# A change to a kernel

A Trainium2 kernel in raw Bass. Each change is traced through the code before it is run; then its result is given, and at the end why.

## The inputs

From the reference program:

~~~python
D_MODEL = 1024
BATCH = 1
SEQ = 512
DEPTH = 1
N_META = 16
EPS = 1e-6
ROPE_THETA = 10000.0
GLA_HEADS = 4
GLA_DK = 64
GLA_DV = 128
GLA_LOWRANK = 16
GLA_GATE_NORM = 16.0
GLA_CHUNK = 64
DSA_HEADS = 8
DSA_HD = 64
IDX_HEADS = 8
IDX_HD = 64
TOPK_MAX = 256
Q_BLOCK = 128
D_FF = 2816
GLA_WIDTH = GLA_HEADS * GLA_DV
DSA_WIDTH = DSA_HEADS * DSA_HD
MIX_WIDTH = GLA_WIDTH + DSA_WIDTH
IN_SIZES = (GLA_HEADS * GLA_DK, GLA_HEADS * GLA_DK, GLA_WIDTH, GLA_WIDTH, GLA_LOWRANK,
            DSA_WIDTH, DSA_WIDTH, DSA_WIDTH, IDX_HEADS * IDX_HD, IDX_HD, IDX_HEADS)
IN_COLS = sum(IN_SIZES)
kernel_name = "hymba_gla_dsa_macaron"
_drawn_inputs = setup_inputs
def setup_inputs(seed: int = 0) -> dict:
    key = jax.random.key(seed)
    ks = jax.random.split(key, 20)
    f32 = jnp.float32
    def w(k, shape, fan_in):
        return jax.random.normal(k, shape, f32) * (fan_in ** -0.5)
    def gain(k, shape):
        return 1.0 + 0.02 * jax.random.normal(k, shape, f32)
    return {
        "x": jax.random.normal(ks[0], (BATCH, SEQ, D_MODEL), f32),
        "meta_tokens": jax.random.normal(ks[1], (N_META, D_MODEL), f32),
        "ffn1_norm": gain(ks[2], (DEPTH, D_MODEL)),
        "ffn1_w_gate": w(ks[3], (DEPTH, D_MODEL, D_FF), D_MODEL),
        "ffn1_w_up": w(ks[4], (DEPTH, D_MODEL, D_FF), D_MODEL),
        "ffn1_w_down": w(ks[5], (DEPTH, D_FF, D_MODEL), D_FF),
        "mix_norm": gain(ks[6], (DEPTH, D_MODEL)),
        "w_in": w(ks[7], (DEPTH, D_MODEL, IN_COLS), D_MODEL),
        "gla_w_a2": w(ks[8], (DEPTH, GLA_LOWRANK, GLA_HEADS * GLA_DK), GLA_LOWRANK),
        "gla_b_a": 0.01 * jax.random.normal(ks[9], (DEPTH, GLA_HEADS * GLA_DK), f32),
        "gla_head_norm": gain(ks[10], (DEPTH, GLA_DV)),
        "w_out": w(ks[11], (DEPTH, MIX_WIDTH, D_MODEL), MIX_WIDTH),
        "ffn2_norm": gain(ks[12], (DEPTH, D_MODEL)),
        "ffn2_w_gate": w(ks[13], (DEPTH, D_MODEL, D_FF), D_MODEL),
        "ffn2_w_up": w(ks[14], (DEPTH, D_MODEL, D_FF), D_MODEL),
        "ffn2_w_down": w(ks[15], (DEPTH, D_FF, D_MODEL), D_FF),
        "final_norm": gain(ks[16], (D_MODEL,)),
    }
def setup_inputs(seed=0):
    import zlib
    import numpy as np
    out = dict(_drawn_inputs(seed))
    spreads = {}
    factors = {'ffn1_norm': 4.279,
     'mix_norm': 2.689,
     'gla_b_a': 8.0,
     'gla_head_norm': 6.431,
     'ffn2_norm': 7.825,
     'final_norm': 2.857}
    for name, (base, spread) in spreads.items():
        noise = np.random.default_rng([zlib.crc32(name.encode()), seed]).standard_normal(out[name].shape)
        drawn = base * np.exp(spread * noise) if base else spread * noise
        out[name] = __import__('jax').numpy.asarray(drawn.astype(out[name].dtype))
    for name, factor in factors.items():
        out[name] = (out[name] * factor).astype(out[name].dtype)
    return out
~~~

## The kernel

This version passes the check below. Parts that the changes do not touch are left out, as marked.

~~~python
import math
from contextlib import ExitStack
import concourse.bass as bass
from concourse import mybir
F32 = mybir.dt.float32
F32R = mybir.dt.float32r
U8 = mybir.dt.uint8
ALU = mybir.AluOpType
ACT = mybir.ActivationFunctionType
AX_X = mybir.AxisListType.X
P = 128
D = 1024
KT = D // P
META, SEQ = 16, 512
TOK = META + SEQ
HALF = TOK // 2
# ... lines 17 to 19 left out
GLA_HEADS, DK, DV = 4, 64, 128
HD = 64
HEADS = 8
TOPK = min(256, SEQ // 4)
# ... lines 24 to 29 left out
GROUPS = [(0, 8), (8, 8), (16, FT - 16)]
FFN_UNITS = 2 * FT + KT * len(GROUPS)
C_GQK, C_GV, C_GR, C_GA, C_DQK, C_DV, C_IQ, C_IK = 0, 512, 1024, 1536, 1552, 2576, 3088, 3600
N_GA, N_IKW, G_COL = 16, HD + HEADS, 96
M_IQ, M_IKW, M_GV, M_DQK, M_DV, M_GQK, M_GR, MIX_UNITS = 0, 4, 5, 9, 17, 21, 25, 29
N_DQK = 8
U_FFN1 = 0
U_MIX = U_FFN1 + FFN_UNITS
# ... lines 38 to 40 left out
BLK = [(0, TOPK)] + [(TOPK + 100 * i, 100) for i in range((TOK - TOPK) // 100)]
SEEN = [s + n for s, n in BLK]
MASK_AT = [sum(SEEN[:b]) for b in range(len(BLK))]
WIN = [(w, min(P, TOK - w)) for w in range(0, TOK, P)]
# ... lines 45 to 48 left out
RC_BLK = [4, 5, 6, 7, 8]
OUT_HALVES = [(4, 2), (4, 3), (4, 0), (4, 1), (0, 0), (0, 1), (0, 2), (0, 3)]
# ... lines 51 to 62 left out
def build(nc, x, meta, ffn1, ffn2, mix_norm, w_in, w_a2, b_a, head_norm, w_out, final_norm,
          cos_t, sin_t, out):
    ctx = ExitStack()
    with ctx:
        def sb(name, shape, dt=F32, scope=ctx):
            return scope.enter_context(nc.sbuf_tensor(name, shape, dt))
        def sem(name):
            return ctx.enter_context(nc.semaphore(name))
        ps = ctx.enter_context(nc.psum_tensor("ps", [P, 8, 512], F32))
# ... lines 72 to 81 left out
        ident = sb("ident", [P, P])
# ... lines 83 to 88 left out
        scrap = sb("scrap", [P, 1])
        n_orow = len(WIN) * GLA_HEADS
        pick = sb("pick", [P, 2 * n_orow - 1])
        ffn_scope = ExitStack()
        ah = sb("ah", [P, KT, TOK], F32R, ffn_scope)
        al = sb("al", [P, KT, TOK], F32R, ffn_scope)
        xin = sb("xin", [P, 5, D], F32, ffn_scope)
        ffn_scope.close()
        pja = sb("pja", [P, 8, TOK])
# ... lines 98 to 104 stand in the diff
        ikga = sb("ikga", [P, 2, TOK])
        ik, ga = ikga[:, 0, :], ikga[:, 1, :]
        gb = sb("gb", [P, 2, TOK])
        tri = sb("tri", [P, P])
        lvm = sb("lvm", [P, len(LEVELS), P], U8)
        S = t1[:, 0:GLA_HEADS * DV].rearrange("p (g n) -> p g n", g=GLA_HEADS)
        small = sb("small", [P, 112])
        rcol = small[:, 0:10]
        iwt = small[:, 16:48]
        orow = t0[0:len(WIN) * GLA_HEADS, 0:P]
        rout = small[:, 76:80]
        top8 = [small[:, 96:104], small[:, 104:112]]
        elast = small[:, 56:66]
        wa2 = sb("wa2", [N_GA, 2, P])
        iqs, iq_lo = ah, al[:, 0:4, :]
        index_scope = ExitStack()
        iks = sb("iks", [P, 2, TOK], F32R, index_scope)
        index_scope.close()
        gla_scope = ExitStack()
        xa = sb("xa", [P, 2, TOK], F32, gla_scope)
        xb = sb("xb", [P, 2, TOK], F32, gla_scope)
        gv = sb("gv", [P, 5, 512], F32, gla_scope)
        gla_scope.close()
# ... lines 128 to 137 stand in the diff
        oT = dv[:, :, :].rearrange("p c n -> p (c n)")[:, 0:4 * TOK].rearrange("p (a n) -> p a n", a=4)
        nba = small[:, 48:50]
        def at_win(w):
            width = WIN[w][1]
# ... lines 142 to 165 left out
        tok_turned, tok_kept, v_kept = sem("tok_turned"), sem("tok_kept"), sem("v_kept")
# ... lines 167 to 169 left out
        z_done, gate_neg, gate_abs, gate_exp, gate_ln, gate_g, gate_cum = (
            sem("z_done"), sem("gate_neg"), sem("gate_abs"), sem("gate_exp"), sem("gate_ln"), sem("gate_g"),
            sem("gate_cum"))
        zq_zero, picked = sem("zq_zero"), sem("picked")
        gqk_scaled, lv_diff, lv_exp, lv_x, lv_mm, at_done = (
            sem("gqk_scaled"), sem("lv_diff"), sem("lv_exp"), sem("lv_x"), sem("lv_mm"), sem("at_done"))
        kd_turned, kd_kept, s_mm, s_new, o_mm = (
            sem("kd_turned"), sem("kd_kept"), sem("s_mm"), sem("s_new"), sem("o_mm"))
        o_sq, o_sum, o_var, o_inv, o_rstd, gr_kept, gr_silu, o_spread, m_hi, m_lo = (
            sem("o_sq"), sem("o_sum"), sem("o_var"), sem("o_inv"), sem("o_rstd"), sem("gr_kept"),
# ... lines 180 to 187 stand in the diff
        g_hi, g_lo = sem("g_hi"), sem("g_lo")
        o_gated, o_normed, tri_done, nba_done = sem("o_gated"), sem("o_normed"), sem("tri_done"), sem("nba_done")
        at_act, h_early, out_even, sq2_done = sem("at_act"), sem("h_early"), sem("out_even"), sem("sq2_done")
# ... lines 191 to 203 left out
        def keep_x(eng, n):
            c, w = x_cols(n)
            eng.wait_ge(x_turned, n + 1)
            src = ps[:, n % 8, 0:4 * w].rearrange("p (k n) -> p k n", k=4)
            dst = h[:, 4 * (n % 2):4 * (n % 2) + 4, c:c + w]
            if n % 2 == 1:
                eng.activation(dst, src, ACT.Copy).then_inc(x_kept_act, 1)
            else:
                eng.tensor_copy(dst, src).then_inc(x_kept, 1)
        x_kept_act, sq0_done = sem("x_kept_act"), sem("sq0_done")
        def keep_y(eng, half):
            eng.wait_ge(rstd_done, 4)
            for t in range(4):
                eng.wait_ge(y_turned, 4 * half + t + 1)
                src, dst = ps[:, 4 * half + t, :], xin[:, t, 512 * half:512 * half + 512]
                if half:
                    eng.activation(dst, src, ACT.Copy, scale=rout[:, t:t + 1]).then_inc(y_kept_act, 1)
                else:
                    eng.tensor_scalar(dst, src, rout[:, t:t + 1], None, ALU.mult).then_inc(y_kept, 1)
# ... lines 223 to 254 left out
        def pe_mixer(pe, product, product_k, norm_product):
            for m in range(5):
# ... lines 257 to 260 left out
                rows = G_COL + N_GA if m == M_IKW else P
# ... lines 262 to 280 left out
            def out_mm(n, k, dd, c):
                k0, pair = OUT_HALVES[n]
# ... lines 283 to 338 left out
            for n, (b, hd) in enumerate(INDEX):
                q = index_pair(n)
                if n == 0:
                    pe.wait_ge(v_kept, 1)
# ... lines 343 to 347 left out
                else:
                    if n == 3:
                        pe.wait_ge(v_kept, 2)
                    pe.wait_ge(relu_done, n - 2)
                s, w = BLK[b]
                for a, (k0, kn) in enumerate(key_parts(b)):
                    kn = max(kn, 256)
# ... lines 355 to 376 left out
            for q in range(4):
                v_unit(M_DV, q, BLK)
            def fill_step(n):
                m, k = divmod(n, KT)
                u = U_MIX + FILL_UNITS[m]
                if k == 0:
                    pe.wait_ge(w_split, u + RING + 1)
                    if m == 0:
                        pe.wait_ge(v_kept, 4)
                    else:
                        fill_kept(pe, m - 1)
# ... lines 388 to 400 stand in the diff
                if t >= 2:
                    turn_free(pe, t - 2)
                for c in range(b + 1):
                    sc, wc = BLK[c]
# ... lines 405 to 429 stand in the diff
                    pe.wait_ge(w_split, u + RING + 1)
                for k in range(k0, k1):
                    mm = product_k(u % RING, 6, P, xh, xl, k, KT, k, 1)
                if k1 == KT:
                    mm.then_inc(w_used, 1)
            pe.wait_ge(q_roped, 8)
            pe.wait_ge(pj_kept, 5 + N_DQK)
# ... lines 437 to 464 stand in the diff
                                          kdx[:, t, w * P:(w + 1) * P], ident[:, :])
                mm.then_inc(kd_turned, 1)
            n = 0
            for g in range(NLV):
# ... lines 469 to 471 left out
                else:
                    if g == 1:
                        gate_steps(2, 4, KT)
                        turn_kd(0)
                        turn_kd(1)
                    elif g == 2:
                        pe.wait_ge(gr_kept, 3)
                        gate_steps(3, 0, 4)
                    elif g == 3:
                        gate_steps(3, 4, KT)
# ... lines 482 to 484 left out
                        out_step(0, g - 4)
                    pe.wait_ge(lv_x, 3 * g)
                    if g == 2:
# ... lines 488 to 497 stand in the diff
                        s, width = WIN[w]
                        if g == 0:
                            for hd in range(GLA_HEADS):
# ... lines 501 to 511 left out
            pe.wait_ge(at_done, AT_DVE)
# ... lines 513 to 556 left out
            pe.wait_ge(o_gated, 2 * len(WIN))
# ... lines 558 to 580 left out
        def key_parts(b):
            n = SEEN[b]
            return [(0, n)] if n <= 512 else [(0, HALF), (HALF, n - HALF)]
        def key_view(ap, b):
            return ap if SEEN[b] <= 512 else halves(ap)
        def key_psum(b, w, bank):
            return ps[0:w, bank, 0:SEEN[b]] if SEEN[b] <= 512 else ps[0:w, bank:bank + 2, 0:HALF]
        o_square = [xb, gq]
        ATT_ORDER = [4, 3, 2, 1, 0]
        N_ATT = HEADS * len(BLK)
        def att_step(n):
# ... lines 592 to 598 stand in the diff
            if n_head % HEADS == 3 and n_head > HEADS:
                TURNS.append((False, n_head // HEADS - 1))
        TURNS.append((False, len(BLK) - 1))
        FILL_UNITS = [M_GQK, M_GQK + 1, M_GQK + 2, M_GQK + 3, M_GR, M_GR + 1]
        def fill_kept(eng, m):
            if m < 4:
                eng.wait_ge(gqk_scaled, m + 1)
            else:
                eng.wait_ge(gr_kept, m - 3)
        def by_dve(n):
            return n % 2 == 0
        def probs_kept(eng, n):
            eng.wait_ge(pt_dve if by_dve(n) else pt_act, n // 2 + 1)
        def turn_free(eng, t):
            is_head, n = TURNS[t]
# ... lines 614 to 620 stand in the diff
            eng.wait_ge(p_turned, n + 1)
            if n >= 3:
                eng.wait_ge(pv_done, n - 2)
            src, dst = ps[:, 4 + t % 2, 0:(b + 1) * w], pt[:, n % 3, 0:(b + 1) * w]
            if by_dve(n):
                eng.tensor_copy(dst, src).then_inc(pt_dve, 1)
            else:
                eng.activation(dst, src, ACT.Copy).then_inc(pt_act, 1)
# ... lines 629 to 635 stand in the diff
                act.activation(halves(dst), ps[0:rows, bank:bank + 2, 0:HALF], ACT.Copy).then_inc(pj_kept, 1)
            def keep_v(dst, m0, blocks, cols, first):
                act.wait_ge(w_used, U_MIX + m0 + 3 + RING + 1)
# ... lines 639 to 647 stand in the diff
                if m == 1:
                    root(1)
                if m < 4:
                    keep(2 * m, iq[:, m, :], P, U_MIX + m)
                elif m == 4:
                    keep(0, ik[0:HD, :], HD, U_MIX + m)
            for m in range(4):
                act.wait_ge(rope_done, m + 1)
                for e in range(2):
                    rows = slice(HD * e, HD * (e + 1))
                    act.activation(iqs[rows, 2 * m + e, :], iq[rows, m, :], ACT.Copy).then_inc(iq_his, 1)
            hi(U_MIX + M_GV + 2)
            act.wait_ge(rope_done, 5)
            act.activation(iks[0:HD, 0, :], ik[0:HD, :], ACT.Copy).then_inc(ik_his, 1)
# ... lines 662 to 674 left out
            for t in range(2):
                act.wait_ge(z_done, t + 1)
                z = ps[:, 4 + 2 * t:6 + 2 * t, 0:HALF]
                act.activation(halves(t01[:, t, :]), z, ACT.Relu, scale=-1.0, bias=nba[:, t:t + 1]).then_inc(gate_neg, 1)
                act.activation(halves(gb[:, t, :]), z, ACT.Abs, bias=ba[:, t:t + 1]).then_inc(gate_abs, 1)
            hi(u + 2)
            hi(u + 3)
            for r in range(N_DQK):
                if r >= 2:
                    hi(u + r + 2)
                keep(2 * (r % 4), pjb[:, r, :], P, u + r)
                if r == 1:
                    act.wait_ge(gate_abs, 2)
                    act.activation(gb[:, :, :], gb[:, :, :], ACT.Exp, scale=-1.0).then_inc(gate_exp, 1)
                if r == 2:
                    act.wait_ge(gate_exp, 1)
# ... lines 691 to 697 stand in the diff
            def probs(n):
# ... lines 699 to 729 stand in the diff
                    n = steps_before(g) + k
                    g4, c = GLA_HEADS * len(ws), ws[0] * GLA_HEADS * P
                    act.wait_ge(lv_mm, n + 1)
                    for m in range(P // (2 * b)):
                        rows = slice(2 * b * m, 2 * b * m + b)
                        src = ps[rows, lv_bank(n), 0:g4 * P // 2].rearrange("p (g m b) -> p g m b", g=g4, b=b)
                        dst = AT[rows, c:c + g4 * P].rearrange("p (g m a b) -> p g m a b", g=g4, a=2, b=b)
                        last = act.activation(dst[:, :, m, 1, :], src[:, :, m, :], ACT.Copy)
                    last.then_inc(at_act, 1)
            def kd_keep(c):
                act.wait_ge(kd_turned, c + 1)
                act.activation(kdt[:, 2 * c:2 * c + 2, :, :], ps[:, c, :].rearrange(
                    "p (w t n) -> p w t n", w=2, t=2), ACT.Copy).then_inc(kd_kept, 1)
# ... lines 743 to 745 left out
            for g in range(2, NLV):
# ... lines 747 to 749 left out
                if g == 5:
                    act.activation(qe, gb[:, :, :], ACT.Exp, scale=-1.0 / GATE_NORM).then_inc(qe_exp, 1)
                    act.activation(elast.rearrange("p (t w) -> p t w", t=2)[:, :, 0:FULL_WIN],
                                   gb[:, :, P - 1:FULL_WIN * P:P], ACT.Exp, scale=-1.0 / GATE_NORM).then_inc(el_exp, 1)
# ... lines 754 to 756 left out
            act.wait_ge(at_done, AT_DVE)
# ... lines 758 to 772 left out
            for hd in range(GLA_HEADS):
                act.wait_ge(o_normed, hd + 1)
                act.activation(ah[:, 4 + hd, META:TOK], oT[:, hd, META:TOK], ACT.Copy).then_inc(g_hi, 1)
            hi(U_OUT + 7)
            for d in range(KT):
# ... lines 778 to 782 left out
                act.activation(t01[:, d % 2, META:TOK], h[:, d, META:TOK], ACT.Square).then_inc(sq2_done, 1)
        def dve_mixer(dve, prep, prep_lo):
            dve.wait_ge(rstd_done, 2)
            dve.wait_ge(mix_loaded, 48)
            dve.tensor_tensor(cosr, cosr, rstd[:, :], ALU.mult).then_inc(tables_done, 1)
            dve.tensor_tensor(sinr, sinr, rstd[:, :], ALU.mult).then_inc(tables_done, 1)
# ... lines 789 to 817 left out
            for hd in range(HEADS):
                m, e = divmod(hd, 2)
                rows = slice(HD * e, HD * (e + 1))
                dve.wait_ge(iq_his, hd + 1)
                dve.tensor_tensor(iq_lo[rows, m, :], iq[rows, m, :], iqs[rows, hd, :].bitcast(F32),
                                  ALU.subtract).then_inc(iq_los, 1)
            dve.wait_ge(w_used, U_MIX + M_GV + 3 + RING + 1)
            for b in range(2, len(WIN)):
                n = WIN[b][1]
                dve.tensor_scalar(gv[0:n, b, :], ps[0:n, V_BANKS[M_GV][b], :], rcol[0:n, RC_WIN[b]:RC_WIN[b] + 1], None,
                                  ALU.mult).then_inc(v_kept_dve, 1)
            for n, (b, hd) in enumerate(INDEX):
# ... lines 830 to 834 left out
                if hd == 0:
                    dve.tensor_scalar(sc, r, weight, None, ALU.mult).then_inc(acc_done, 1)
                else:
                    dve.wait_ge(acc_done, n - 1)
                    dve.scalar_tensor_tensor(out=sc, in0=r, scalar=weight, in1=sc, op0=ALU.mult,
                                             op1=ALU.add).then_inc(acc_done, 1)
            dve.wait_ge(acc_done, 32)
            for b in range(len(BLK)):
# ... lines 843 to 846 left out
                else:
                    dve.tensor_tensor(own, own, tri[0:w, 0:w], ALU.add).then_inc(tri_done, 1)
# ... lines 849 to 865 left out
            def select_end(pair):
                for c, top, sc in blocks(pair):
                    dve.wait_ge(top_taken, 2 * (pair + 1) * rounds + c + 1)
                    dve.tensor_scalar(sc, sc, TAKEN * 0.5, NEG, ALU.is_gt, ALU.mult).then_inc(mask_done, 1)
            for pair in range(2):
                with dve.Fori(0, rounds // 4) as i:
                    for j in range(4):
                        select(pair, j, i)
                select_end(pair)
            dve.wait_ge(mask_done, 5)
            dve.wait_ge(lv_step, 5 * len(LEVELS))
            def masked(n):
                b, hd, s, w = att_step(n)
# ... lines 879 to 900 stand in the diff
                dst = pja[:, 4 + m, :] if m < 4 else gr[(m - 4) // 2][:, m % 2, :]
                dve.wait_ge(w_used, U_MIX + unit + RING + 1)
                dve.scalar_tensor_tensor(out=halves(dst), in0=ps[:, bank:bank + 2, 0:HALF],
                                         scalar=DK ** -0.5 if m < 2 else 1.0, in1=halves(rstd[:, :]), op0=ALU.mult,
                                         op1=ALU.mult).then_inc(gqk_scaled if m < 4 else gr_kept, 1)
            def gate_work(n):
                if n == 1:
                    dve.wait_ge(gate_ln, 1)
                    dve.wait_ge(gate_neg, 2)
                    dve.tensor_tensor(t01[:, :, :], t01[:, :, :], gb[:, :, :], ALU.add).then_inc(gate_g, 1)
                elif 2 <= n < 2 + 2 * len(WIN):
                    t, (s, w) = (n - 2) // len(WIN), WIN[(n - 2) % len(WIN)]
                    dve.wait_ge(gate_g, 1)
                    dve.tensor_tensor_scan(gb[:, t, s:s + w], ones[:, 0:w], t01[:, t, s:s + w], 0.0, ALU.mult,
                                           ALU.add).then_inc(gate_cum, 1)
                elif 12 <= n < 16:
                    e, z = n % 2, zq[(n - 12) // 2]
                    dve.wait_ge(gate_cum, 2 * len(WIN))
                    dve.memset(z[64 * (1 - e):64 * (1 - e) + DK, :, e, :], 0.0).then_inc(zq_zero, 1)
                elif n == 25:
                    for t in range(2):
                        b3 = gb[:, t, 0:FULL_WIN * P].rearrange("p (w n) -> p w n", n=P)
                        x3 = kdx[:, t, :].rearrange("p (w n) -> p w n", n=P)
                        dve.tensor_tensor(x3, b3[:, :, P - 1:P].broadcast_to([P, FULL_WIN, P]), b3,
                                          ALU.subtract).then_inc(kd_diff, 1)
                elif n == 28:
                    dve.wait_ge(kd_exp, 1)
                    dve.wait_ge(gqk_scaled, 4)
                    for t in range(2):
                        dve.tensor_tensor(kdx[:, t, :], kdx[:, t, :], gk[:, t, 0:FULL_WIN * P],
                                          ALU.mult).then_inc(kd_ready, 1)
            def level_diff(g):
                if g >= 3:
                    dve.wait_ge(lv_mm, steps_before(g - 1))
                b5, x5 = lv_ap(gb, g), lv_ap(xbuf[g % 2], g)
                s = LEVELS[g - 1]
                ref = b5[:, :, :, 0, s - 1:s].broadcast_to([P, 2, b5.shape[2], s])
# ... lines 938 to 966 stand in the diff
                x5, k5, q5 = lv_ap(xbuf[g % 2], g), lv_ap(gk, g), lv_ap(gq, g)
                m, b = x5.shape[2], LEVELS[g - 1]
                for e in range(2):
                    rows = slice(64 * e, 64 * e + DK)
                    z = zq[g % 2][rows, :, e, 0:m * b].rearrange("p t (m b) -> p t m b", b=b)
                    dve.tensor_tensor(z, x5[rows, :, :, 1, :], q5[rows, :, :, 1, :], ALU.mult).then_inc(lv_x, 1)
                dve.tensor_tensor(x5[:, :, :, 0, :], x5[:, :, :, 0, :], k5[:, :, :, 0, :], ALU.mult).then_inc(lv_x, 1)
            def level_take(g):
                for k, ws in enumerate(lv_steps(g)):
# ... lines 976 to 979 left out
                    if g == 0:
                        src = ps[0:width, bank:bank + 2, 0:2 * width].rearrange("p e (t n) -> p t e n", t=2)
                        sel = ident[0:width, 0:width].unsqueeze(1).unsqueeze(1).broadcast_to([width, 2, 2, width])
                        dve.tensor_tensor(at_win(w), src, sel, ALU.mult).then_inc(at_done, 1)
                    else:
                        b, g4 = LEVELS[g - 1], GLA_HEADS * len(ws)
                        dve.wait_ge(at_done, n)
                        src = ps[0:width, bank, 0:g4 * width // 2].rearrange("p (g m b) -> p g m b", g=g4, b=b)
# ... lines 988 to 991 left out
                        dve.copy_predicated(dst[:, :, :, 1, :], sel, src).then_inc(at_done, 1)
            level_take(0)
            for g in range(1, NLV):
# ... lines 995 to 1001 left out
                if g == 5:
                    dve.wait_ge(qe_exp, 1)
                    dve.tensor_tensor(qe, qe, gq, ALU.mult).then_inc(qe_ready, 1)
# ... lines 1005 to 1008 left out
            def add_early(d):
                dve.wait_ge(w_used, U_OUT + (d - 4) // 2 + RING + 1)
                part = h[:, d, META:TOK]
                dve.tensor_tensor(part, ps[:, EARLY_BANK[d], :], part, ALU.add).then_inc(h_early, 1)
# ... lines 1013 to 1082 left out
        def _(sp):
# ... lines 1084 to 1100 left out
            def ffn_loads(weights, u0):
                _, w_gate, w_up, w_down = weights
# ... lines 1103 to 1183 left out
        def _(pool):
            pool.sem_inc(w_split, RING)
            pool.memset(ident[:, :], 0.0).then_inc(c_zero, 1)
# ... lines 1187 to 1193 left out
            def lo(u, i=None):
                slot = u % RING
                pool.wait_ge(w_hi, at(i, RING, u + 1))
                pool.tensor_tensor(wl[:, slot, :], raw[:, slot, :], wh[:, slot, :].bitcast(F32),
                                   ALU.subtract).then_inc(w_split, 1)
# ... lines 1199 to 1211 left out
            for n, s in enumerate(LEVELS):
# ... lines 1213 to 1230 left out
                                   channel_multiplier=-1).then_inc(lv_step, 1)
                steps += 1
                pool.wait_ge(lv_step, steps)
                pool.tensor_copy(lvm[:, n, :], scratch).then_inc(lv_step, 1)
# ... lines 1235 to 1241 stand in the diff
            for n in range(8):
                lo(U_MIX + M_DQK + 3 + n)
                pool.wait_ge(swapped[5 + n], 64)
                s = sw[:, n % 4, :]
                pool.tensor_tensor(s, s, sinr, ALU.mult).then_inc(q_sin, 1)
                pool.tensor_tensor(pjb[:, n, :], pjb[:, n, :], cosr, ALU.mult).then_inc(q_cos, 1)
                pool.wait_ge(q_sin, n + 1)
                pool.wait_ge(q_cos, n + 1)
                pool.tensor_tensor(pjb[:, n, :], pjb[:, n, :], s, ALU.add).then_inc(q_roped, 1)
            lo(U_MIX + M_DV + 3)
# ... lines 1252 to 1261 left out
        def _(act):
            def hi(u, i=None):
                slot = u % RING
                if u == U_MIX + M_IKW:
                    act.wait_ge(ikw_loaded, 16)
                if i is None and u >= U_END:
                    return
                act.wait_ge(w_in_slot[slot], at(i, 16, 16 * (u // RING + 1)))
                act.wait_ge(w_used, at(i, RING, u + 1))
                act.activation(wh[:, slot, :], raw[:, slot, :], ACT.Copy).then_inc(w_hi, 1)
            def prep_hi(norm, d, h_count):
                act.wait_ge(h_done, h_count + 1)
                tk = tokens_of(norm)
                act.activation(xh[:, d, tk], h[:, d, tk], ACT.Copy, scale=gains[:, norm, d:d + 1]).then_inc(x_hi, 1)
# ... lines 1276 to 1279 left out
            def ffn(u0, number, norm):
# ... lines 1281 to 1284 left out
                for f0, cnt in GROUPS:
# ... lines 1286 to 1293 left out
                    first = 1 if f0 == 0 else 0
# ... lines 1295 to 1303 left out
                    last = f0 == GROUPS[-1][0]
                    for d in range(KT):
# ... lines 1306 to 1308 left out
                        elif last:
                            act.wait_ge(sq_done, 3 * KT + d + 1)
                            act.activation(h[:, d, tk], h[:, d, tk], ACT.Copy,
                                           scale=gains[:, 3, d:d + 1]).then_inc(y_done, 1)
# ... lines 1313 to 1336 left out
        def _(dve):
# ... lines 1338 to 1370 left out
            def ffn(u0, number, norm):
# ... lines 1372 to 1376 left out
                for f0, cnt in GROUPS:
# ... lines 1378 to 1398 left out
                    last = f0 == GROUPS[-1][0]
# ... lines 1400 to 1442 left out
        def _(pe):
# ... lines 1444 to 1465 left out
            def ffn(u0, number, norm):
# ... lines 1467 to 1470 left out
                for f0, cnt in GROUPS:
# ... lines 1472 to 1486 left out
                    first = 1 if f0 == 0 else 0
# ... lines 1488 to 1569 left out
~~~

## The check

Each version is built for the chip and then run in the instruction-level simulator with its race detector on. The run must end, and the outputs must be finite and agree with the reference within bounds. A version can fail by a data race, a semaphore race, a deadlock, NaN or inf, wrong values, a read of memory that it has not written, or a refusal by the build. The simulator fills memory that was never written with NaN and refuses most reads of bytes that still belong to an earlier tile.

## Change 1, to the kernel above

~~~diff
--- before.py
+++ after.py
@@ -98,7 +98,7 @@
         iq = sb("iq", [P, 4, TOK])
         sw = sb("sw", [P, 4, TOK])
         pjb = sb("pjb", [P, 8, TOK])
-        dv = sb("dv", [P, 5, HEADS * (HD + 1)])
+        dv = sb("dv", [P, 5, HEADS * HD])
         mask = sb("mask", [P, sum(SEEN)])
         cs = sb("cs", [P, 2, TOK])
         cosr, sinr = cs[:, 0, :], cs[:, 1, :]
@@ -128,10 +128,10 @@
         lg = sb("lg", [P, 4, TOK])
         sw_flat = sw[:, :, :].rearrange("p a n -> p (a n)")
         pt = sw_flat[:, 0:3 * 512].rearrange("p (a n) -> p a n", a=3)
-        onat = sw_flat[:, 3 * 512:3 * 512 + HEADS * HD]
-        dv_heads = dv[:, :, :].rearrange("p c (h d) -> p c h d", d=HD + 1)
+        ospread = sw_flat[:, 3 * 512:3 * 512 + 512]
         stat = small[:, 66:76]
-        rinv = small[:, 80:88]
+        psum_of = [small[:, 16:24], small[:, 24:32]]
+        rinv = [small[:, 32:40], small[:, 40:48]]
         gq, gk = pja[:, 4:6, :], pja[:, 6:8, :]
         gr = [cs[:, :, :], pjb[:, 6:8, :]]
         AT = pjb[:, 0:4, :].rearrange("p a n -> p (a n)")
@@ -180,8 +180,8 @@
             sem("gr_silu"), sem("o_spread"), sem("m_hi"), sem("m_lo"))
         qk_done, lg_done, exp_done = sem("qk_done"), sem("lg_done"), sem("exp_done")
         p_turned, pt_dve, pt_act = sem("p_turned"), sem("pt_dve"), sem("pt_act")
-        pv_done, sum_inv, o_scaled, n_turned = sem("pv_done"), sem("sum_inv"), sem("o_scaled"), sem("n_turned")
-        dv_ones = sem("dv_ones")
+        pv_done, sum_inv, o_scaled = sem("pv_done"), sem("sum_inv"), sem("o_scaled")
+        r_spread, r_kept, tail_done, tail_min = sem("r_spread"), sem("r_kept"), sem("tail_done"), sem("tail_min")
         kd_ready, qe_ready, kd_diff, kd_exp, qe_exp, el_exp, s_zero = (
             sem("kd_ready"), sem("qe_ready"), sem("kd_diff"), sem("kd_exp"), sem("qe_exp"), sem("el_exp"),
             sem("s_zero"))
@@ -388,13 +388,23 @@
                 mm = product_k(u % RING, 0, P, xh, xl, k, KT, k, 1)
                 if k == KT - 1:
                     mm.then_inc(w_used, 1)
-            def logits(n):
-                b, hd, s, w = att_step(n)
-                pair, e = hd // 2, HD * (hd % 2)
-                for a, (k0, kn) in enumerate(key_parts(b)):
-                    mm = pe.matmul(ps[0:w, qk_bank(n) + a, 0:kn], pjb[e:e + HD, pair, s:s + w],
-                                   pjb[e:e + HD, 4 + pair, k0:k0 + kn], start=True, stop=True)
-                mm.then_inc(qk_done, 1)
+            def logits(p):
+                for n in (2 * p, 2 * p + 1):
+                    b, hd, s, w = att_step(n)
+                    pair, e = hd // 2, HD * (hd % 2)
+                    pe.matmul(ps[0:w, qk_bank(n), 0:main_keys(b)], pjb[e:e + HD, pair, s:s + w],
+                              pjb[e:e + HD, 4 + pair, 0:main_keys(b)], start=True, stop=True).then_inc(qk_done, 1)
+            def tails(e):
+                b, _, s, w = att_step(0)
+                if e == 0:
+                    pe.wait_ge(v_kept, 6)
+                else:
+                    pe.wait_ge(tail_done, 1)
+                for hd in range(e, HEADS, 2):
+                    rows = slice(HD * e, HD * (e + 1))
+                    mm = pe.matmul(ps[0:w, TAIL_BANK, tail_cols(hd)], pjb[rows, hd // 2, s:s + w],
+                                   pjb[rows, 4 + hd // 2, 512:TOK], start=True, stop=True)
+                mm.then_inc(tail_done, 1)
             def turn_probs(n, t):
                 b, hd, s, w = att_step(n)
                 pe.wait_ge(exp_done, n + 1)
@@ -405,25 +415,36 @@
                     mm = pe.transpose(ps[0:wc, 4 + t % 2, c * w:(c + 1) * w], lg[0:w, n % 4, sc:sc + wc],
                                       ident[0:w, 0:w])
                 mm.then_inc(p_turned, 1)
-            def values(n):
+            def values(p):
+                n = 2 * p
                 b, hd, s, w = att_step(n)
+                i = n // HEADS
+                if n == 0:
+                    pe.wait_ge(v_kept, 7)
+                if hd == 0 and i == 1:
+                    pe.wait_ge(lg_done, HEADS)
+                if hd == 0 and i >= 2:
+                    pe.wait_ge(o_scaled, i - 1)
                 probs_kept(pe, n)
-                if hd == 0 and n:
-                    pe.wait_ge(o_scaled, n // HEADS)
-                c0 = (hd % 4) * (HD + 1)
+                probs_kept(pe, n + 1)
+                o = ps[:, pv_bank(i), (hd // 2) * w:(hd // 2 + 1) * w]
                 for c in range(b + 1):
                     wc = BLK[c][1]
-                    mm = pe.matmul(ps[0:w, 2 + hd // 4, c0:c0 + HD + 1], pt[0:wc, n % 3, c * w:(c + 1) * w],
-                                   dv_heads[0:wc, c, hd, :], start=(c == 0), stop=(c == b))
-                mm.then_inc(pv_done, 1)
-            def turn_out(i, t):
+                    for e in range(2):
+                        mm = pe.matmul(o[HD * e:HD * (e + 1), :], dv[0:wc, c, (hd + e) * HD:(hd + e + 1) * HD],
+                                       pt[0:wc, (n + e) % 3, c * w:(c + 1) * w], start=(c == 0), stop=(c == b))
+                        if c == b:
+                            mm.then_inc(pv_done, 1)
+            def spread_sums(i, t):
                 s, w = BLK[ATT_ORDER[i]]
-                pe.wait_ge(o_scaled, i + 1)
+                pe.wait_ge(sum_inv, i + 1)
                 turn_free(pe, t - 2)
-                for j in range(4):
-                    mm = pe.transpose(ps[:, 4 + t % 2, j * w:(j + 1) * w], onat[0:w, j * P:(j + 1) * P],
-                                      ident[0:w, 0:w])
-                mm.then_inc(n_turned, 1)
+                for hd in range(HEADS):
+                    e, j = HD * (hd % 2), hd // 2
+                    mm = pe.matmul(ps[e:e + HD, 4 + t % 2, j * w:(j + 1) * w],
+                                   rinv[i % 2][0:w, hd:hd + 1].broadcast_to([w, HD]), ident[0:w, 0:w],
+                                   start=True, stop=True)
+                mm.then_inc(r_spread, 1)
             def gate_steps(m, k0, k1):
                 u = U_MIX + M_GR + m
                 if k0 == 0:
@@ -437,28 +458,28 @@
             logits(0)
             for k in range(KT):
                 fill_step(k)
-            for t, (is_head, n) in enumerate(TURNS):
-                if not is_head:
-                    if n == len(BLK) - 1:
-                        pe.wait_ge(lg_done, N_ATT)
-                        gate_steps(2, 0, 2)
-                        values(N_ATT - 1)
-                        gate_steps(2, 2, 4)
-                    turn_out(n, t)
-                    continue
-                if n + 1 < N_ATT:
-                    pe.wait_ge(lg_done, n + 1 if n + 1 <= HEADS else n)
-                    logits(n + 1)
-                if n == 0:
-                    pe.wait_ge(v_kept, 7)
-                    pe.wait_ge(dv_ones, 1)
-                else:
-                    values(n - 1)
-                fill_step(KT + n)
-                turn_probs(n, t)
+                if k in (1, 2):
+                    tails(k - 1)
+            for p in range(PAIRS):
+                if p + 1 < PAIRS:
+                    pe.wait_ge(lg_done, 2 * p + 2)
+                    logits(p + 1)
+                fill_step(KT + 2 * p)
+                if p:
+                    values(p - 1)
+                fill_step(KT + 2 * p + 1)
+                for n in (2 * p, 2 * p + 1):
+                    turn_probs(n, TURNS.index((True, n)))
+                if p % 4 == 1 and p > 4:
+                    spread_sums(p // 4 - 1, TURNS.index((False, p // 4 - 1)))
+            pe.wait_ge(lg_done, N_ATT)
+            gate_steps(2, 0, 2)
+            values(PAIRS - 1)
+            spread_sums(len(BLK) - 1, len(TURNS) - 1)
+            gate_steps(2, 2, 4)
             def turn_kd(c):
                 pe.wait_ge(kd_ready, 2)
-                pe.wait_ge(at_done, 3)
+                pe.wait_ge(at_done, 4)
                 for w in (2 * c, 2 * c + 1):
                     for t in range(2):
                         mm = pe.transpose(ps[:, c, (2 * (w % 2) + t) * P:(2 * (w % 2) + t + 1) * P],
@@ -488,10 +509,12 @@
                         pe.wait_ge(kd_kept, 2)
                     pe.wait_ge(at_done, steps_before(max(g - 1, 1)))
                 for k, ws in enumerate(lv_steps(g)):
-                    if g == 0 and k == 1:
-                        pe.wait_ge(m_lo, len(BLK))
+                    if g == 0 and k == 0:
+                        fill_kept(pe, 5)
+                    elif g == 0 and k == 1:
+                        pe.wait_ge(r_kept, len(BLK))
                     elif g == 0 and k == 2:
-                        fill_kept(pe, 5)
+                        pe.wait_ge(o_scaled, len(BLK))
                     elif g == 0 and k >= 3:
                         pe.wait_ge(at_done, k - 2)
                     for w in ws:
@@ -592,7 +615,15 @@
             b = ATT_ORDER[n // HEADS]
             return (b, n % HEADS) + BLK[b]
         def qk_bank(n):
-            return 6 if n < HEADS else 6 + n % 2
+            return 6 + n % 2
+        def main_keys(b):
+            return min(SEEN[b], 512)
+        PAIRS = N_ATT // 2
+        TAIL_BANK, TAIL = 3, TOK - 512
+        def tail_cols(n):
+            return slice(TAIL * n, TAIL * (n + 1))
+        def pv_bank(i):
+            return 2 + i % 2
         TURNS = []
         for n_head in range(N_ATT):
             TURNS.append((True, n_head))
@@ -614,7 +645,7 @@
             if is_head:
                 probs_kept(eng, n)
             else:
-                eng.wait_ge(m_lo, n + 1)
+                eng.wait_ge(r_kept, n + 1)
         def keep_probs(eng, n):
             b, hd, s, w = att_step(n)
             t = TURNS.index((True, n))
@@ -629,7 +660,7 @@
         def lv_bank(n):
             g = STEPS[n][0]
             k = n - steps_before(g)
-            return (2, 4, 0)[k % 3] if g == 0 else (2, 3, 4)[k] if g % 2 else (0, 1, 5)[k]
+            return (0, 4, 2)[k % 3] if g == 0 else (2, 3, 4)[k] if g % 2 else (0, 1, 5)[k]
         def act_mixer(act, hi, prep_hi, root):
             def keep(bank, dst, rows, u, i=None):
                 act.wait_ge(w_used, at(i, 4, u + RING + 1))
@@ -639,9 +670,6 @@
                 act.wait_ge(tok_kept, 4)
                 for b, (s, n) in enumerate(blocks[0:first]):
                     src, to = ps[0:n, V_BANKS[m0][b], :], dst[0:n, b]
-                    if m0 == M_DV:
-                        src = src.rearrange("p (h d) -> p h d", d=HD)
-                        to = to[:, :, 0:HD]
                     act.activation(to, src, ACT.Copy, scale=rcol[0:n, cols[b]:cols[b] + 1]).then_inc(v_kept, 1)
             for m in range(5):
                 hi(U_MIX + m + 2)
@@ -691,7 +719,7 @@
                     act.activation(gb[:, :, :], gb[:, :, :], ACT.Ln, bias=1.0).then_inc(gate_ln, 1)
             for q in range(4):
                 hi(U_MIX + M_DV + q + 2)
-            keep_v(dv_heads, M_DV, BLK, RC_BLK, 5)
+            keep_v(dv[:, :, :], M_DV, BLK, RC_BLK, 5)
             hi(U_MIX + M_GQK + 2)
             hi(U_MIX + M_GQK + 3)
             act.activation(scrap[:, :], scrap[:, :], ACT.Exp).then_inc(scrap_done, 1)
@@ -699,31 +727,46 @@
                 b, hd, s, w = att_step(n)
                 row = lg[0:w, n % 4, 0:SEEN[b]]
                 act.wait_ge(lg_done, n + 1)
-                act.activation(row, row, ACT.Exp, scale=-1.0, bias=stat[0:w, n % 4:n % 4 + 1]).then_inc(exp_done, 1)
+                i = n // HEADS
+                if n % HEADS == 0 and i >= 2:
+                    act.wait_ge(sum_inv, i - 1)
+                act.activation(row, row, ACT.Exp, scale=-1.0, bias=stat[0:w, n % 4:n % 4 + 1],
+                               accum_out=psum_of[i % 2][0:w, n % HEADS:n % HEADS + 1]).then_inc(exp_done, 1)
+            def keep_spread(i):
+                w = BLK[ATT_ORDER[i]][1]
+                t = TURNS.index((False, i))
+                act.wait_ge(r_spread, i + 1)
+                if i:
+                    act.wait_ge(m_lo, i)
+                act.activation(ospread[:, 0:4 * w], ps[:, 4 + t % 2, 0:4 * w], ACT.Copy).then_inc(r_kept, 1)
+            def out_hi(i):
+                s, w = BLK[ATT_ORDER[i]]
+                act.wait_ge(o_scaled, i + 1)
+                act.activation(ah[:, 0:4, s:s + w], ospread[:, 0:4 * w].rearrange("p (j n) -> p j n", j=4),
+                               ACT.Copy).then_inc(m_hi, 1)
             def level_exp(g):
                 act.wait_ge(lv_diff, 2 * g)
                 part = xbuf[g % 2][:, :, 0:TOK if TOK % (2 * LEVELS[g - 1]) == 0 else FULL_WIN * P]
                 act.activation(part, part, ACT.Exp, scale=-1.0 / GATE_NORM).then_inc(lv_exp, 1)
             probs(0)
-            for is_head, n in TURNS:
-                if is_head:
-                    if n + 1 < N_ATT:
-                        probs(n + 1)
-                    if not by_dve(n):
-                        keep_probs(act, n)
-                    if n % KT == 1:
-                        hi(U_MIX + M_GR + n // KT)
+            probs(1)
+            for p in range(PAIRS):
+                for n in (2 * p, 2 * p + 1):
+                    if n + 2 < N_ATT:
+                        probs(n + 2)
                     if n == 26:
                         act.wait_ge(kd_diff, 2)
                         act.activation(kdx, kdx, ACT.Exp, scale=-1.0 / GATE_NORM).then_inc(kd_exp, 1)
-                else:
-                    if n == len(BLK) - 1:
-                        level_exp(1)
-                    s, w = BLK[ATT_ORDER[n]]
-                    t = TURNS.index((False, n))
-                    act.wait_ge(n_turned, n + 1)
-                    act.activation(ah[:, 0:4, s:s + w], ps[:, 4 + t % 2, 0:4 * w].rearrange(
-                        "p (j n) -> p j n", j=4), ACT.Copy).then_inc(m_hi, 1)
+                keep_probs(act, 2 * p + 1)
+                if p > 4 and p % 4 == 2:
+                    out_hi(p // 4 - 1)
+                if p > 4 and p % 4 == 1:
+                    keep_spread(p // 4 - 1)
+                if p % 4 == 0:
+                    hi(U_MIX + M_GR + p // 4)
+            keep_spread(len(BLK) - 1)
+            out_hi(len(BLK) - 1)
+            level_exp(1)
             def level_take(g):
                 b = LEVELS[g - 1]
                 for k, ws in enumerate(lv_steps(g)):
@@ -879,22 +922,37 @@
                 dve.wait_ge(qk_done, n + 1)
                 if n >= 4:
                     dve.wait_ge(p_turned, n - 3)
-                src = ps[0:w, qk_bank(n), 0:SEEN[b]] if SEEN[b] <= 512 else ps[0:w, qk_bank(n):qk_bank(n) + 2, 0:HALF]
-                dve.tensor_tensor_reduce(out=key_view(lg[0:w, n % 4, 0:SEEN[b]], b), in0=src,
-                                         in1=key_view(mask[0:w, MASK_AT[b]:MASK_AT[b] + SEEN[b]], b), scale=-HD ** -0.5,
-                                         scalar=3.0e38, op0=ALU.add, op1=ALU.min,
+                m = main_keys(b)
+                first = 3.0e38
+                if m < SEEN[b]:
+                    first = stat[0:w, 4 + n % 4:5 + n % 4]
+                    dve.wait_ge(tail_done, 2)
+                    dve.tensor_tensor_reduce(out=lg[0:w, n % 4, m:SEEN[b]], in0=ps[0:w, TAIL_BANK, tail_cols(hd)],
+                                             in1=mask[0:w, MASK_AT[b] + m:MASK_AT[b] + SEEN[b]], scale=-HD ** -0.5,
+                                             scalar=3.0e38, op0=ALU.add, op1=ALU.min,
+                                             accum_out=first).then_inc(tail_min, 1)
+                    dve.wait_ge(tail_min, n + 1)
+                dve.tensor_tensor_reduce(out=lg[0:w, n % 4, 0:m], in0=ps[0:w, qk_bank(n), 0:m],
+                                         in1=mask[0:w, MASK_AT[b]:MASK_AT[b] + m], scale=-HD ** -0.5,
+                                         scalar=first, op0=ALU.add, op1=ALU.min,
                                          accum_out=stat[0:w, n % 4:n % 4 + 1]).then_inc(lg_done, 1)
+            def invert_sums(i):
+                w = BLK[ATT_ORDER[i]][1]
+                dve.wait_ge(exp_done, HEADS * (i + 1))
+                if i >= 2:
+                    dve.wait_ge(r_spread, i - 1)
+                dve.reciprocal(rinv[i % 2][0:w, :], psum_of[i % 2][0:w, :]).then_inc(sum_inv, 1)
             def scale_out(i):
+                w = BLK[ATT_ORDER[i]][1]
+                dve.wait_ge(pv_done, HEADS * (i + 1))
+                dve.wait_ge(r_kept, i + 1)
+                dve.tensor_tensor(ospread[:, 0:4 * w], ps[:, pv_bank(i), 0:4 * w], ospread[:, 0:4 * w],
+                                  ALU.mult).then_inc(o_scaled, 1)
+            def out_lo(i):
                 s, w = BLK[ATT_ORDER[i]]
-                o = ps[0:w, 2:4, 0:4 * (HD + 1)].rearrange("p a (h d) -> p a h d", d=HD + 1)
-                r = rinv[0:w, :].rearrange("p (a h) -> p a h", a=2)
-                dve.wait_ge(pv_done, HEADS * (i + 1))
-                dve.reciprocal(r.unsqueeze(3), o[:, :, :, HD:HD + 1]).then_inc(sum_inv, 1)
-                if i:
-                    dve.wait_ge(n_turned, i)
-                dve.wait_ge(sum_inv, i + 1)
-                dve.tensor_tensor(onat[0:w, :].rearrange("p (a h d) -> p a h d", a=2, d=HD), o[:, :, :, 0:HD],
-                                  r.unsqueeze(3).broadcast_to([w, 2, 4, HD]), ALU.mult).then_inc(o_scaled, 1)
+                dve.wait_ge(m_hi, i + 1)
+                dve.tensor_tensor(al[:, 0:4, s:s + w], ospread[:, 0:4 * w].rearrange("p (j n) -> p j n", j=4),
+                                  ah[:, 0:4, s:s + w].bitcast(F32), ALU.subtract).then_inc(m_lo, 1)
             def keep_fill(m):
                 unit = M_GQK + m
                 bank = 6 if m > 5 else 0
@@ -938,29 +996,30 @@
                 dve.tensor_tensor(x5[:, :, :, 0, :], ref, b5[:, :, :, 0, :], ALU.subtract).then_inc(lv_diff, 1)
                 dve.tensor_tensor(x5[:, :, :, 1, :], b5[:, :, :, 1, :], ref, ALU.subtract).then_inc(lv_diff, 1)
             masked(0)
-            for is_head, n in TURNS:
-                if is_head:
-                    if n % KT == 0:
-                        keep_fill(n // KT)
-                    if n + 1 < N_ATT:
-                        masked(n + 1)
-                    gate_work(n)
-                    if n % HEADS == 0 and n:
-                        scale_out(n // HEADS - 1)
-                    if by_dve(n):
-                        keep_probs(dve, n)
-                else:
-                    if n == len(BLK) - 1:
-                        keep_fill(5)
-                        dve.wait_ge(p_turned, N_ATT)
-                        dve.wait_ge(gate_cum, 2 * len(WIN))
-                        level_diff(1)
-                        scale_out(n)
-                    s, w = BLK[ATT_ORDER[n]]
-                    t = TURNS.index((False, n))
-                    dve.wait_ge(m_hi, n + 1)
-                    dve.tensor_tensor(al[:, 0:4, s:s + w], ps[:, 4 + t % 2, 0:4 * w].rearrange(
-                        "p (j n) -> p j n", j=4), ah[:, 0:4, s:s + w].bitcast(F32), ALU.subtract).then_inc(m_lo, 1)
+            masked(1)
+            for p in range(PAIRS):
+                if p % 4 == 0:
+                    keep_fill(p // 4)
+                for n in (2 * p, 2 * p + 1):
+                    if n + 2 < N_ATT:
+                        masked(n + 2)
+                if p > 3 and p % 4 == 0:
+                    invert_sums(p // 4 - 1)
+                gate_work(2 * p)
+                gate_work(2 * p + 1)
+                keep_probs(dve, 2 * p)
+                if p > 4 and p % 4 == 2:
+                    scale_out(p // 4 - 1)
+                if p > 4 and p % 4 == 3:
+                    out_lo(p // 4 - 1)
+            last = len(BLK) - 1
+            invert_sums(last)
+            keep_fill(5)
+            dve.wait_ge(p_turned, N_ATT)
+            dve.wait_ge(gate_cum, 2 * len(WIN))
+            level_diff(1)
+            scale_out(last)
+            out_lo(last)
             dve.wait_ge(gqk_scaled, 4)
             def level_x(g):
                 dve.wait_ge(lv_exp, g)
@@ -1235,7 +1294,6 @@
                 steps += 1
             run(1 + len(LEVELS), U_MIX + 6 - 1 - len(LEVELS))
             pool.wait_ge(h_done, H_OUT)
-            pool.memset(dv_heads[:, :, :, HD:HD + 1], 1.0).then_inc(dv_ones, 1)
             run(U_MIX + 6, M_DQK - 6)
             for n in range(3):
                 lo(U_MIX + M_DQK + n)
~~~

### Trace

1. Hunks in order.
- `dv` goes from [P,5,520] to [P,5,512].
- `onat`/`dv_heads` go; `ospread` is sw_flat 1536:2048. `psum_of` is small 16:32 and `rinv` is small 32:48.
- Semaphores: `n_turned` and `dv_ones` out; `r_spread`, `r_kept`, `tail_done`, `tail_min` in.
- PE: logits by pairs, `tails` in bank 3, `values` transposed into bank 2 or 3, `spread_sums` in bank 4 or 5, new loop, `turn_kd` on `at_done` 4, level 0 waits changed.
- Helpers: `qk_bank`, `main_keys`, `pv_bank`, `turn_free`, `lv_bank` order (0,4,2).
- ACT: `keep_v` plain, exp with `accum_out`, `keep_spread`, `out_hi`, new loop.
- DVE: split `masked`, `invert_sums`, `scale_out`, `out_lo`, new loop.
- Pool: ones memset removed.

2. Sizes. TOK=528, BLK widths 128,100,100,100,100, SEEN 128..528, 40 heads, 20 pairs. `oT` takes 4*528=2112 of dv's 2560 columns, so it fits. `xin` (5120) overlays pjb (4224) and 896 columns of dv, still inside it. SBUF shrinks.

3. Does small 16:48 still hold `iwt`? The index weights are read by DVE operations ending at `acc_done` 32. The first new write is ACT's exp, behind `lg_done` 1, which DVE raises later. The rinv write is on DVE later still. No printed attention line reads `iwt`.

4. Logits. Pair p writes bank 6 (rows 0:64) and bank 7 (rows 64:128). Two row tiles may not write one bank together, as the Trainium skill's PSUM page states; here the banks differ. Pair p+1 waits `lg_done` 2p+2, so both banks have been read. `masked(2p+3)` needs `p_turned` 2p, reached in PE iteration p-1.

5. Tails. Even heads use row tile 0 and odd heads row tile 64, all in bank 3. `pe.wait_ge(tail_done, 1)` separates the groups. Columns are 16*hd, at most 128, each a single start matmul, and start clears bits, not data. The wait on `v_kept` 6 equals 2 for gv plus dv blocks 0..3. V_BANKS is not printed; the fill wait of 4 for banks 0 and 1 fits block b in bank b.

6. `turn_probs(0)` writes bank 4 and lost the `v_kept` 7 wait before it. Is `keep_v` of bank 4 finished? It waits `exp_done` 1, raised by an ACT instruction after `keep_v`. ACT is a strict FIFO, and the printed `last.then_inc(at_act, 1)` covers several earlier activations the same way. The wait for 7 is kept in `values(0)`, before dv is read. The removed `dv_ones` guarded only the ones column, which no longer exists.

7. Masked, heads 0..7: the tail reduce writes lg 512:528 and stat column 4+n%4 (at most 7 of 10), with `tail_done` 2 waited. `dve.wait_ge(tail_min, n + 1)` covers the same-engine read of the seed. The main reduce seeds its min with that [w,1] operand. The Vector page allows [P,1] scalar operands in general; the Trainium skill does not say it for this reduce form, so some risk stays. For n>=8 m equals SEEN and the old form runs on one bank.

8. Exp sums. `accum_out` goes to column n%8 of psum_of[i%2]. Reuse at n=16 waits `sum_inv` 1, raised by DVE at p=4; n=32 waits 3, raised at p=12. `invert_sums(i)` waits `exp_done` 8(i+1) and, for i>=2, `r_spread` i-1, which frees rinv.

9. Values. lhsT is [wc,64], rhs [wc,w], output [64,w] at partitions 0 or 64. Do the two interleaved accumulations clear each other? Start clears bits per bank and quadrant; e=0 covers quadrants 0,1 and e=1 covers 2,3, so they are independent. Heads finish before the next column range starts. Four ranges of 128 fit 512. Bank 2 at i=0 follows `v_kept` 7; bank 3 at i=1 waits `lg_done` 8, after all tail reads; i>=2 waits `o_scaled` i-1, the reader of that bank two blocks back.

10. pt slots: `keep_probs(n)` waits `pv_done` n-2. `values(p-1)` sits before `turn_probs(2p)`, and `keep_probs(2p+1)` needs head 2p-2 only, inside `values(p-1)`. No cycle; for head 39 it needs 37, from `values(18)` at p=19.

11. TURNS puts (False,0) at 12, then 21, 30, 39, 44. PE spreads at p=5,9,13,17 after heads 11,19,27,35, matching that order. t=12 waits for head 10 kept; head 13 at t=14 waits `r_kept` 1. The matmul gives rinv[token] on 64 partitions per head, matching the value layout.

12. Output chain for i=0: DVE inverts at p=4, PE spreads at p=5, ACT keeps at p=5, DVE scales at p=6, ACT `out_hi` at p=6, DVE `out_lo` at p=7. `keep_spread(1)` at p=9 waits `m_lo` 1. For i=3: 16, 17, 18, 19. Tail: DVE inverts 4, runs `keep_fill(5)` and `level_diff(1)`, then waits `r_kept` 5; ACT reaches `keep_spread(4)` before `level_exp(1)`. PE needs only `sum_inv` 5. This ends.

13. Other waits. Fill steps 8..47 finish six units; `keep_fill(j)` at p=4j meets the wait in fill step 8+8j. ACT waits `kd_diff` 2 at n=26 (p=13); DVE gives it at p=12, and DVE waits `kd_exp` at p=14. `hi` calls keep their unit order, at p=0,4,..16 against heads 1,9,..33.

14. Level 0 uses banks 0-1, 4-5, 2-3, 0-1, 4-5. k=0 waits gate fill 5; k=1 `r_kept` 5, after ACT's head 39 copy from bank 5; k=2 `o_scaled` 5; k=3 and 4 wait `at_done` 1 and 2. `turn_kd` writes banks 0 and 1, last read by step 3, so 4 is the right count.

15. The PE lost its `m_lo` 5 wait. Does the output product read `ah`/`al` too soon? `out_step` runs at g>=4, behind `at_done` and `lv_x`; DVE raises these after `out_lo(last)` in its FIFO, and `m_lo` implies `m_hi`. That orders it.

16. Forecast: no ordering, aliasing or layout fault follows from the printed lines. The riskiest new access is the bank 3 sharing between tails and block 1 values, closed by `pe.wait_ge(lg_done, HEADS)`. What remains is the tensor seed of the reduce and the unprinted V_BANKS. A pass is expected.

Verdict before the run: it passes the check (chance of passing: 82 in 100).

### Result

The version passed the check. It also gave the right result on a Trainium2 chip.

## Why change 1 passed

A near version failed with a data race:

~~~text
PsumBankConflict: PSUM bank conflict (core 0): PE WRITE(ps) and the earlier PE WRITE(ps) both use PSUM bank 3, partitions 0-31, and nothing orders them: the earlier instruction is PE instruction #4199 and engine PE is only synchronized with PE instructions through #4175. PSUM collision: two Tensor Engine matmuls from different row tiles (stationary operands at SBUF partitions 0 and 64, tiling mode 64x128) write the same PSUM bank quadrant (partitions 0-99 and 0-99) without ordering. The PE array runs different row tiles of one tiling mode concurrently; on trn2 this is NRT error 1004 (PSUM_COLLISION) at 4 or more fp32 columns per matmul and silently wrong sums at 1-2 columns.
[cut]
~~~

From that version to this one:

~~~diff
--- before.py
+++ after.py
@@ -399,4 +399,6 @@
                 if e == 0:
                     pe.wait_ge(v_kept, 6)
+                else:
+                    pe.wait_ge(tail_done, 1)
                 for hd in range(e, HEADS, 2):
                     rows = slice(HD * e, HD * (e + 1))
@@ -457,6 +459,6 @@
             for k in range(KT):
                 fill_step(k)
-                if k in (2, 3):
-                    tails(k - 2)
+                if k in (1, 2):
+                    tails(k - 1)
             for p in range(PAIRS):
                 if p + 1 < PAIRS:
@@ -478,5 +480,5 @@
             def turn_kd(c):
                 pe.wait_ge(kd_ready, 2)
-                pe.wait_ge(at_done, 3)
+                pe.wait_ge(at_done, 4)
                 for w in (2 * c, 2 * c + 1):
                     for t in range(2):
@@ -925,5 +927,5 @@
                 if m < SEEN[b]:
                     first = stat[0:w, 4 + n % 4:5 + n % 4]
-                    dve.wait_ge(tail_done, 1 + hd % 2)
+                    dve.wait_ge(tail_done, 2)
                     dve.tensor_tensor_reduce(out=lg[0:w, n % 4, m:SEEN[b]], in0=ps[0:w, TAIL_BANK, tail_cols(hd)],
                                              in1=mask[0:w, MASK_AT[b] + m:MASK_AT[b] + SEEN[b]], scale=-HD ** -0.5,
~~~

The easiest place to break is `tails`. Both calls write bank 3 at `ps[0:w, TAIL_BANK, tail_cols(hd)]` with w = 100. Even heads take operands from partitions 0:64, odd heads from 64:128, so the two groups use different row tiles of the PE array.

The rule comes from the Trainium skill's PSUM page and from the message: different row tiles of one tiling mode may not write one PSUM bank quadrant at the same time, even in disjoint columns. Queue order does not protect this, because row tiles run concurrently.

The near version's run shows what happens without an order: two PE writes to bank 3, "stationary operands at SBUF partitions 0 and 64", with nothing between them. Of its differing lines, `else: pe.wait_ge(tail_done, 1)` supplies that order. `tail_done` reaches 1 on the last even matmul, and the TensorE page says matmuls complete in program order, so all four even tails have landed before an odd one starts. The fill step between the two calls was no substitute. That the pair is an even and an odd tail is read from bank, partitions and tiling mode; the message does not name the source lines.

Logits avoid the same collision by banks: `return 6 + n % 2` gives each row tile its own. The two halves of `values` both start at partition 0, one row tile, and write different quadrants.

The trace in hindsight. Step 5 decided it, with the row-tile rule from step 4; step 14 rightly recounted `at_done` 4.

Step 12 is false in "PE needs only `sum_inv` 5": `spread_sums` also calls `turn_free(pe, t - 2)`, here turn 42, head 38 kept. `values(PAIRS - 1)` has already waited for that, so the end holds. Step 13 is false in "Fill steps 8..47 finish six units": those 40 steps are five units; steps 0..7 did the first.

Steps 5 and 6 leaned on the left-out V_BANKS, step 5 by a guess from the fill wait. The check's pass does not show that layout, but it shows that these waits suffice and that the [w,1] seed of step 7 works in the simulated run; the separate chip run gave right results too.

To carry over. When per-head matmuls of one tiling mode with operands at partitions 0 and 64 are packed into one PSUM bank quadrant, check that a wait or an explicit drain separates the two row tiles, since disjoint columns and PE queue order do not.
